# A change to a kernel

A Trainium2 kernel in Tile. Each change is traced through the code before it is run; then its result is given, and at the end why.

## The inputs

From the reference program:

~~~python
D_MODEL = 2048
BATCH = 1
SEQ = 256
DEPTH = 1
CHUNK = 64
Q_BLOCK = 128
N_MEM = 256
EPS = 1e-6
D_FF = 5504
MLA_HEADS = 8
QK_NOPE = 128
QK_ROPE = 64
V_HEAD = 128
Q_LORA = 512
KV_LORA = 256
ROPE_THETA = 10000.0
RWKV_HEADS = 16
RWKV_HEAD = 64
RWKV_WIDTH = RWKV_HEADS * RWKV_HEAD
DECAY_LORA = 64
A_LORA = 64
GATE_LORA = 128
LNX_EPS = 64e-5
MEM_HEADS = 4
MEM_HEAD = 256
N_BRANCH = 2
MLA_COLS = Q_LORA + KV_LORA + QK_ROPE
RWKV_COLS = 3 * RWKV_WIDTH + DECAY_LORA + A_LORA + GATE_LORA
GATE_COLS = N_BRANCH * D_MODEL
IN_COLS = MLA_COLS + RWKV_COLS + GATE_COLS
kernel_name = 'hybrid_mla_rwkv7_gated_macaron_layer'
~~~

The reference program's inputs, by name, type and shape:

~~~text
x: float32 [1, 256, 2048]
mem: float32 [1, 256, 2048]
positions: int32 [1, 256]
n_ffn1_pre: float32 [1, 2048]
n_ffn1_post: float32 [1, 2048]
w_ffn1_gate: float32 [1, 2048, 5504]
w_ffn1_up: float32 [1, 2048, 5504]
w_ffn1_down: float32 [1, 5504, 2048]
n_mix_pre: float32 [1, 2048]
n_mix_post: float32 [1, 2048]
w_in: float32 [1, 2048, 8256]
b_gate: float32 [1, 4096]
n_q_lat: float32 [1, 512]
w_uq: float32 [1, 512, 1536]
n_kv_lat: float32 [1, 256]
w_ukv: float32 [1, 256, 2048]
w_oa: float32 [1, 1024, 2048]
mu_shift: float32 [1, 3328]
w0: float32 [1, 1024]
w_w2: float32 [1, 64, 1024]
a0: float32 [1, 1024]
w_a2: float32 [1, 64, 1024]
w_g2: float32 [1, 128, 1024]
k_k: float32 [1, 1024]
k_a: float32 [1, 1024]
r_k: float32 [1, 16, 64]
lnx_w: float32 [1, 1024]
lnx_b: float32 [1, 1024]
w_ob: float32 [1, 1024, 2048]
w_o: float32 [1, 2048, 2048]
n_x_pre: float32 [1, 2048]
n_x_post: float32 [1, 2048]
n_mem: float32 [1, 2048]
w_cq: float32 [1, 2048, 1024]
w_ckv: float32 [1, 2048, 2048]
w_co: float32 [1, 1024, 2048]
n_ffn2_pre: float32 [1, 2048]
n_ffn2_post: float32 [1, 2048]
w_ffn2_gate: float32 [1, 2048, 5504]
w_ffn2_up: float32 [1, 2048, 5504]
w_ffn2_down: float32 [1, 5504, 2048]
~~~

## The kernel

This version passes the check below. Parts that the changes do not touch are left out, as marked.

~~~python
import math
from contextlib import ExitStack, contextmanager
import numpy as np
import concourse.bass as bass
import concourse.tile as tile
from concourse import mybir
from concourse.masks import make_identity
from concourse._compat import with_exitstack
F32 = mybir.dt.float32
F32R = mybir.dt.float32r
I32 = mybir.dt.int32
AF = mybir.ActivationFunctionType
# ... lines 13 to 15 left out
P = 128
D = 2048
T = 256
NT = T // P
KD = D // P
DFF = 5504
KF = DFF // P
# ... lines 23 to 27 left out
SKEW = 4
# ... lines 29 to 46 left out
NC = T // CHUNK
GP = 4
HEADS_G = 2 * GP
PAIRS = 2 * GP
# ... lines 51 to 56 left out
def _constants():
# ... lines 58 to 60 left out
    before = np.where(a[None, :] < 32, b[:, None] < a[None, :] % 32, b[:, None] <= a[None, :] % 32)
    out["gram"] = np.concatenate([before, np.roll(before, 32, axis=1)], axis=1).astype(np.float32)
# ... lines 63 to 68 left out
class Passage:
    def __init__(self, L, gain, spill=None):
        self.L, self.gain, self.spill = L, gain, spill
        self.wide = spill is not None
        self.h = L.hpool.tile([P, KD, 2, T], F32R, tag="hT", name="hT", bufs=1)
        flat = self.h.rearrange("p k a t -> p (k a t)")
        at = lambda i: flat[:, KD * T + i * WT : KD * T + (i + 1) * WT]
        self.slots = [(at(0), at(1)), (at(2), at(3))]
        self.ss = [L.stat.tile([P, 4], F32, tag="ss", name="ss") for _ in range(NT)]
        self.r, self.late = [], []
        self.row = L.lazy_row(lambda: self.r)
        self.parts = self.steps()
    def enter(self):
        self.manual = self.L.tc.manual_schedule(engines={mybir.EngineType.PE})
        self.manual.__enter__()
    def go(self, n):
        for _ in range(n):
            next(self.parts)
    def end(self):
        for _ in self.parts:
            pass
        self.manual.__exit__(None, None, None)
    def transposes(self, t, c, out):
        L = self.L
        s = slice(c * 512, (c + 1) * 512)
        self.moved = self.update(t, s)
        if c > 1:
            L.after(self.moved, self.tiled)
# ... lines 97 to 100 left out
    def squares(self, c, prev):
        L = self.L
        for t in range(NT):
            L.after(L.sumsq(L.X[:, t, c * 512 : (c + 1) * 512], self.ss[t][:, c : c + 1]), prev)
    def tile(self, t, c):
        L = self.L
        ts = slice(t * P, (t + 1) * P)
        pool, tag = (L.pst, "tr") if c == 0 else (L.pss, "sm")
        pts = [pool.tile([P, 2, P], F32, tag=tag, name="tr") for _ in range(2)]
        self.transposes(t, c, lambda j: pts[j % 2][:, j // 2, :])
        for j in range(4):
            k = 4 * c + j
            self.cast, self.tiled = L.split(
                pts[j % 2][:, j // 2, :], self.h[:, k, 0, ts], self.h[:, k, 1, ts], L.col(self.gain, k))
    def both(self, c):
        L = self.L
        pts = [L.pst.tile([P, 2, T], F32, tag="tr", name="tr") for _ in range(2)]
# ... lines 118 to 123 left out
    def steps(self):
# ... lines 125 to 134 left out
        if self.wide:
            self.tile(1, 1)
            for f in self.late:
                L.after(f(), self.moved)
# ... lines 139 to 148 left out
class Layer:
    def __init__(self, ctx, tc, a):
# ... lines 151 to 174 left out
        self.first = lambda: nc.scalar.activation(out=warm, in_=self.mhalf, func=AF.Copy, scale=self.mhalf)
# ... lines 176 to 178 left out
        for _ in range(SPIN):
# ... lines 180 to 193 left out
    def c(self, name, rows=P):
        o = 0
        for n, w in CST.items():
            if n == name:
                return self.cst[:rows, o : o + w]
# ... lines 199 to 217 left out
    def weave(self, hot, first, fill, second):
        at = {0: first, 1: second}
        def run(i, g):
            with self.priority(at[i]):
                v = next(g, None)
                at[i] = self.tc.cur_priority
            return v
        with self.tc.manual_schedule(engines={mybir.EngineType.PE}):
            owed = 0.0
            while (want := run(0, hot)) is not None:
                while (not want()) if callable(want) else owed < want:
                    got = run(1, fill)
                    if got is None:
                        break
                    owed += got
                owed = 0.0
            while run(1, fill) is not None:
                pass
    def after(self, ins, prev):
        same = ins.ins.engine == prev.ins.engine
        kind = mybir.DependencyClass.NoSync if same else mybir.DependencyClass.Sync
        self.tc.add_manual_dep(
            ins.ins, prev.ins.name, mybir.DependencyInfo(kind, mybir.DependencyReason.DATA), reason="order")
    def weights(self, w, nk, c0, n, feed=None, still=False, parts=False):
        nc = self.nc
        kt = WT // n
        for k in range(0, nk, kt):
            m = min(kt, nk - k)
            raw = self.wraw.tile([P, WT], F32, tag="wraw", name="wraw")
            if k in self.extra:
                hi, lo = self.extra.pop(k)
# ... lines 249 to 255 left out
            for j, stop in zip(cuts, cuts[1:]):
# ... lines 257 to 259 left out
                e = slice(j * n, (j + step) * n)
                early = feed is not None and k + j == 0
                load = (nc.scalar if early else nc.sync).dma_start(out=raw[:, e], in_=src[:, e])
                if parts and not early:
                    if feed is not None and k + j in (1, 2):
                        self.after(load, self.last_load)
# ... lines 266 to 268 left out
                with self.ahead(self.lead):
                    cast = self.last_cast = nc.scalar.copy(out=hi[:, e], in_=raw[:, e])
                    self.last_split = nc.vector.tensor_sub(
                        out=lo[:, e], in0=raw[:, e], in1=hi[:, e].bitcast(F32))
                prev = self.hold.pop(0) if self.hold else None
                if prev is not None:
                    self.after(cast, prev)
# ... lines 276 to 285 left out
    def lin_ch(self, *args):
        for _ in self.lin_ch_steps(*args):
            pass
    def lin_ch_steps(self, w, nk, c0, n, x, evac, feed=None, before=0, parts=False, spare=False):
# ... lines 290 to 292 left out
        ps = [pool.tile([P, 2, T], F32, tag=tag, name="mm") for _ in range(nt)]
        held = []
        def one(t, k, hi, lo):
            ts = slice(t * P, (t + 1) * P)
            for j in range(nt):
                s = slice(j * P, (j + 1) * P)
# ... lines 299 to 301 left out
        for k, hi, lo in self.weights(w, nk, c0, n, feed, True, parts):
            if k < before:
                held.append((k, hi, lo))
                one(0, k, hi, lo)
                yield k
                if k == before - 1:
# ... lines 308 to 311 left out
            for j in range(nt):
                s = slice(j * P, (j + 1) * P)
# ... lines 314 to 321 left out
        for j in range(nt):
            y = self.tmp.tile([P, T], F32, tag="half", name="half", bufs=2)
            low, tokens = self.plain(ps[j][:, 1, :], y)
            high, _ = self.plain(ps[j][:, 0, :], y)
            nc.scalar.copy(out=tokens, in_=low)
            nc.vector.tensor_add(tokens, tokens, high)
            evac(j, y)
    def lin_tok(self, *args):
        for _ in self.lin_tok_steps(*args):
            pass
    def lin_tok_steps(self, w, nk, c0, n, xh, xl, evac, skew=0, passage=None, before=0):
# ... lines 333 to 336 left out
        ps = [self.psm.tile([P, n], F32, tag="mm", name="mm") for _ in range(NT)]
# ... lines 338 to 345 left out
        for k, hi, lo in self.weights(w, nk, c0, n):
            if k < before:
                held.append((k, hi, lo))
                step(0, *held[-1])
                yield k
                if k == before - 1:
# ... lines 352 to 356 left out
            if k >= nk - skew:
                if passage is not None and not held:
                    passage.enter()
                held.append((k, hi, lo))
# ... lines 361 to 366 left out
        if passage is not None:
            evac(0, ps[0])
            held = [h for h in held if h[0] >= extra + 4] + [h for h in held if h[0] < extra + 4]
            for i, h in enumerate(held):
# ... lines 371 to 408 left out
    def lazy_row(self, r):
        made = []
        def get():
            if not made:
                made.append(self.row(r() if callable(r) else r))
# ... lines 414 to 419 left out
    def split(self, src, hi, lo, g=None):
# ... lines 421 to 423 left out
        return (
            nc.scalar.activation(out=hi, in_=src, func=AF.Copy, scale=g),
            nc.vector.scalar_tensor_tensor(
                out=lo, in0=src, scalar=g, in1=hi.bitcast(F32), op0=ALU.mult, op1=ALU.subtract))
    def transposed(self, src, hi, lo, gain, t, k0):
        nc = self.nc
        m = src.shape[-1] // P
        pt = self.pst.tile([P, m, P], F32, tag="tr", name="tr")
        for j in range(m):
            nc.tensor.transpose(pt[:, j, :], src[:, j * P : (j + 1) * P], self.ident)
        s = slice(t * P, (t + 1) * P)
        if isinstance(hi, list):
            self.split(pt, hi[t][:, k0 : k0 + m, :], lo[t][:, k0 : k0 + m, :])
            return
        if gain is None:
            self.split(pt, hi[:, k0 : k0 + m, s], lo[:, k0 : k0 + m, s])
            return
        for j in range(m):
            self.split(pt[:, j, :], hi[:, k0 + j, s], lo[:, k0 + j, s], self.col(gain, k0 + j))
    def pre_norm(self, gain, update):
        nc = self.nc
        h = self.hpool.tile([P, KD, 2, T], F32R, tag="hT", name="hT", bufs=1)
        hi, lo = h[:, :, 0, :], h[:, :, 1, :]
        ss = [self.stat.tile([P, 4], F32, tag="ss", name="ss") for _ in range(NT)]
        for c in range(4):
            s = slice(c * 512, (c + 1) * 512)
            pts = [self.pst.tile([P, 2, T], F32, tag="tr", name="tr") for _ in range(2)]
# ... lines 451 to 463 left out
    def pre_norm_input(self, srcT, gain, pool, squares, order=False):
        nc = self.nc
        h = pool.tile([P, KD, 2, T], F32R, tag="hT", name="hT", bufs=1)
# ... lines 467 to 472 left out
        def feed(k0, m):
# ... lines 474 to 477 left out
            if k0 and order:
                self.after(load, self.last_load)
            self.last_load = load
            while pending:
                pending.pop()()
# ... lines 483 to 485 left out
            if k0 + m == g + 4:
                pending.append(lambda x=self.xraw: square(g, x))
                if g == KD - 4:
                    pending.pop()()
# ... lines 490 to 505 left out
    def post_norm(self, lin, post, half, gain=None, spill=None):
        nc = self.nc
        y = self.hpool.tile([P, NT, D], F32, tag="big", name="y")
        ss = [self.stat.tile([P, 4], F32, tag="ss", name="ss") for _ in range(NT)]
        before = self.last_split
        r, late = {}, []
        passage = None
        def update(t, s, shared=False):
            x = self.X[:, t, s]
            if late and t == 1:
                late.pop()()
            if shared:
                nc.scalar.activation(out=y[:, t, s], in_=y[:, t, s], func=AF.Copy, scale=r[t])
# ... lines 519 to 522 left out
        for c in range(4):
# ... lines 524 to 527 left out
            s = slice(c * 512, (c + 1) * 512)
            self.after(nc.sync.dma_start(out=g, in_=post[:, s].partition_broadcast(P)), before)
            def evac(t, ps):
# ... lines 531 to 536 left out
                if passage is not None and passage.wide and t == 1:
                    passage.late.append(gained)
                elif passage is None and c == 3 and t == 1:
                    late.append(gained)
# ... lines 541 to 544 left out
    def ffn(self, normed, wg, wu, wd, post, *after):
        nc = self.nc
        passage = normed if isinstance(normed, Passage) else None
        h, row, *feed = (passage.h, passage.row) if passage else normed
        with self.tc.tile_pool(name="hid", bufs=1) as hid:
            mh = hid.tile([P, KF, T], F32R, tag="mh", name="mh")
            ml = hid.tile([P, KF, T], F32R, tag="ml", name="ml")
            def evacs(c0):
# ... lines 553 to 559 left out
                def ev_up(j, ps):
                    k = c0 // P + j
                    nc.vector.tensor_mul(gate[j], ps, gate[j])
                    self.split(gate[j], mh[:, k, :], ml[:, k, :])
                return ev_gate, ev_up
            for c0 in range(0, DFF, 256):
                n = min(256, DFF - c0)
                ev_gate, ev_up = evacs(c0)
                if c0 == 0 and passage is not None:
                    both = (self.lin_ch_steps(wg, KD, c0, n, h, ev_gate, before=4),
                            self.lin_ch_steps(wu, KD, c0, n, h, ev_up, before=4))
                    for steps in both:
                        for _ in zip(range(4), steps):
                            pass
                    passage.go(2)
                    for steps in both:
                        next(steps)
                    passage.end()
                    for k in range(4, KD + 4, 4):
                        for steps in both:
                            for _ in zip(range(4), steps):
                                pass
                    continue
                if c0 == 0:
                    third, ev_third = evacs(256)
                    both = (self.lin_ch_steps(wg, KD, 0, n, h, ev_gate, feed[0], parts=True),
                            self.lin_ch_steps(wu, KD, 0, n, h, ev_up, parts=True),
                            self.lin_ch_steps(wg, KD, 256, n, h, third, parts=True, spare=True))
                    for i, m in enumerate((1, 1, 2, 4, 4, 4)):
                        for steps in both:
                            if i == 5 and steps is both[2]:
                                feed[2]()
                            for _ in zip(range(m), steps):
                                pass
                    for steps in both:
                        for _ in steps:
                            pass
                    self.lin_ch(wu, KD, 256, n, h, ev_third)
# ... lines 598 to 603 left out
                self.lin_ch(wg, KD, c0, n, h, ev_gate)
                self.lin_ch(wu, KD, c0, n, h, ev_up)
            return self.post_norm(
                lambda c, ev, passage: self.lin_tok(
                    wd, KF, c * 512, 512, mh, ml, ev, (7 if passage else SKEW) * (c == 3), passage),
                post, True, *after)
    def rope_tables(self, tp):
# ... lines 611 to 614 left out
        self.after(nc.scalar.dma_start(out=self.inv, in_=self.a["inv"]), self.last_split)
        nc.scalar.dma_start(out=pi, in_=self.a["positions"])
        pf = tp.tile([P, NT], F32, name="pf")
        self.after(nc.vector.tensor_copy(out=pf, in_=pi), self.last_lo)
# ... lines 619 to 637 left out
    def rope(self, pool, x1, x2, o1, o2, t):
# ... lines 639 to 641 left out
        bc = lambda tb: tb[:, t, :].unsqueeze(1).broadcast_to(shape)
        cos, sin = bc(self.cos), bc(self.sin)
# ... lines 644 to 651 left out
    def latent_norm(self, pool, ps, r, n, hi, lo, gain, t):
# ... lines 653 to 659 left out
        nc.scalar.activation(out=cn[:, :n], in_=ps, func=AF.Copy, scale=q)
        self.transposed(cn[:, :n], hi, lo, gain, t, 0)
    def softmax(self, pool, sc, scale):
# ... lines 663 to 667 left out
        nc.vector.tensor_scalar_mul(mx, mx, -scale)
        p = pool.tile([P, 256], F32, tag="p", name="p", bufs=3)
        nc.scalar.activation(out=p[:, :n], in_=sc, func=AF.Exp, bias=mx, scale=scale, accum_out=sm)
# ... lines 671 to 673 left out
    def mla_latents(self, mp, pool, normed):
        nc, w_in = self.nc, self.a["w_in"]
        h, r = normed.h, normed.r
# ... lines 677 to 683 left out
        steps = self.lin_tok_steps(
            w_in, KD, 0, 512, h[:, :, 0], h[:, :, 1],
            lambda t, ps: self.latent_norm(mp, ps, r, 512, self.cqh, self.cql, "n_q_lat", t), before=BEFORE)
        for n in (5, BEFORE - 1, 2):
            for _ in zip(range(n), steps):
                pass
            normed.go(1)
        normed.end()
        self.rope_tables(pool)
        self.rw_columns(mp)
        for _ in steps:
            pass
        def ev(t, ps):
# ... lines 697 to 704 left out
            for j in range(2):
                q = slice(j * 64, j * 64 + 64)
                nc.scalar.copy(out=self.krT[q, j, t * P : (t + 1) * P], in_=pt[q])
        self.lin_tok(w_in, KD, 512, 320, h[:, :, 0], h[:, :, 1], ev)
    def mla_heads(self, pool):
# ... lines 710 to 714 left out
        for c in range(4):
            psk = [self.psm.tile([P, T], F32, tag="mm", name="mm") for _ in range(2)]
            psv = [self.psm.tile([P, T], F32, tag="mm", name="mm") for _ in range(2)]
            for k, hi, lo in self.weights(a["w_ukv"], 2, c * 512, 512):
# ... lines 719 to 722 left out
                for j in range(2):
                    s = slice(j * 256, j * 256 + P)
# ... lines 725 to 728 left out
                for t in range(NT):
                    s = slice(t * P, (t + 1) * P)
# ... lines 731 to 741 left out
        for c in range(4):
            def ev(t, ps):
# ... lines 744 to 752 left out
                s = slice(t * P, (t + 1) * P)
                nc.scalar.copy(out=self.qnT[:, 2 * c : 2 * c + 2, s], in_=pt[:, :2, :])
                nc.vector.tensor_copy(out=self.qrT[:, c, s], in_=pt[:, 2, :])
            self.lin_tok(a["w_uq"], 4, c * 384, 384, self.cqh, self.cql, ev)
    def mla_attend(self, pool):
# ... lines 758 to 762 left out
        scale = 192.0 ** -0.5
        for h in range(8):
            pt = self.pst.tile([P, 3, P], F32, tag="tr", name="tr")
            for qb in range(NT):
                n = (qb + 1) * P
                s = slice(qb * P, (qb + 1) * P)
# ... lines 769 to 773 left out
                p = self.softmax(pool, sc[:, :n], scale)
# ... lines 775 to 779 left out
            vs = slice(h * P, (h + 1) * P)
# ... lines 781 to 783 left out
    def rw_columns(self, pool):
# ... lines 785 to 792 left out
        ):
            so, n = COLS[src]
            self.after(nc.vector.tensor_scalar(
# ... lines 796 to 802 left out
    def shifted(self, pool, out, ps, row, mu, omu):
# ... lines 804 to 806 left out
        nc.scalar.activation(out=out, in_=x, func=AF.Copy, scale=omu)
        nc.vector.scalar_tensor_tensor(
            out=out[:, 1:], in0=x[:, : T - 1], scalar=mu, in1=out[:, 1:], op0=ALU.mult, op1=ALU.add)
    def rw_proj_rk(self, *args):
        for _ in self.rw_proj_rk_steps(*args):
            pass
        return self.rk
    def rw_proj_rk_steps(self, pool, normed, g, k=None, between=()):
        h, row = normed.h, normed.row
# ... lines 816 to 819 left out
        for dst, base, nm in ((k, 1856, "k"), (r, 832, "r")):
            if dst is r:
                yield from between
            for sl in range(2):
                def ev(j, ps):
                    p = 2 * sl + j
                    self.shifted(pool, dst[:, p, :], ps, row, self.col("mu_" + nm, g * GP + p), self.col2("omu_" + nm, g * GP + p))
                for _ in self.lin_ch_steps(w_in, KD, base + g * 512 + sl * 256, 256, h, ev):
                    yield 2 * CH_US
        self.rk = r, k
    def rw_proj_lora(self, pool, normed):
        h, row = normed.h, normed.row
# ... lines 832 to 834 left out
        def ev(j, ps):
# ... lines 836 to 840 left out
            else:
                nc.scalar.activation(out=dst, in_=dst, func=AF.Tanh, scale=0.5)
                nc.vector.tensor_scalar(out=dst, in0=dst, scalar1=0.5, scalar2=0.5, op0=ALU.mult, op1=ALU.add)
        self.lin_ch(self.a["w_in"], KD, 3904, 256, h, ev)
# ... lines 845 to 848 left out
    def rw_proj_v(self, mp, pool, normed):
        h, r = normed.h, normed.r
# ... lines 851 to 858 left out
        for c in range(2):
            s = slice(c * 512, (c + 1) * 512)
            mu = self.gp.tile([P, 512], F32, tag="g", name="g")
            nc.sync.dma_start(out=mu, in_=self.a["mu_v"][:, s].partition_broadcast(P))
            def ev(t, ps):
                cur = mp.tile([P, 512], F32, tag="hn", name="vc", bufs=2)
                prev = pool.tile([P, 512], F32, tag="vp", name="vp", bufs=2)
                nc.scalar.activation(out=cur, in_=ps, func=AF.Copy, scale=r[t])
                nc.gpsimd.dma_start(out=self.vraw[1 + t * P : 1 + (t + 1) * P, s], in_=cur)
                nc.gpsimd.dma_start(out=prev, in_=self.vraw[t * P : (t + 1) * P, s])
                def shift(t=t, s=s, mu=mu):
                    self.after(nc.vector.tensor_sub(prev, prev, cur), self.last_split)
                    nc.vector.tensor_mul(prev, prev, mu)
                    nc.vector.tensor_add(prev, prev, cur)
                    nc.gpsimd.dma_start(out=self.vsh[t * P : (t + 1) * P, s], in_=prev)
                self.later.append(shift)
            for k in self.lin_tok_steps(self.a["w_in"], KD, 2880 + c * 512, 512, h[:, :, 0], h[:, :, 1], ev):
                if k == 12:
                    self.do_later()
    def rw_alloc(self, pool):
        self.pad(pool, 384)
        self.ar = pool.tile([P, 2, NC, GP, 64], F32, tag="ar", name="ar")
        self.bk = pool.tile([P, 2, NC, GP, 64], F32, tag="bk", name="bk")
        self.wc = pool.tile([P, NC, PAIRS], F32, tag="wc", name="wc")
        self.osc = self.dram.tile([T, 1024], F32, name="osc")
    def rw_prep(self, pool, g, bon, ready):
# ... lines 885 to 895 stand in the diff
            for j in range(2):
                p = 2 * p2 + j
                for x in range(2):
                    q = slice(x * 64, (x + 1) * 64)
                    with self.hot():
                        nc.tensor.matmul(
                            pl[x][:, j, :], ww[q, p * P : (p + 1) * P], self.twa[q], start=True, stop=True)
            for j in range(2):
                p = 2 * p2 + j
                for x, (dst, bias) in enumerate(((lw, "hw0"), (ta, "ha0"))):
                    nc.scalar.activation(
                        out=dst[:, p, :], in_=pl[x][:, j, :], func=AF.Tanh,
                        bias=self.col2(bias, g * GP + p), scale=0.5)
        scan = pool.tile([P, NC, CHUNK], F32, tag="ww", name="scan", bufs=2)
        nc.gpsimd.memset(scan, 1.0)
        nc.gpsimd.memset(scan[:, :, 0:1], 0.0)
        scan = scan.rearrange("q c s -> q (c s)")
        yield ready
        r, k = self.rk
        for p in range(GP):
            nc.scalar.activation(out=kk[:, p, :], in_=k[:, p, :], func=AF.Copy, scale=self.col("k_k", g * GP + p))
# ... lines 917 to 921 left out
        sq = p4("sq")
        nc.scalar.activation(out=sq, in_=kk, func=AF.Square)
# ... lines 924 to 926 left out
        for t in range(NT):
            for p in range(GP):
                with self.hot():
                    nc.tensor.matmul(
                        ssp[:, t, :], sq[:, p, t * P : (t + 1) * P], sel[:, p, :],
# ... lines 932 to 936 left out
        x = pool.tile([P, NT, GP, P], F32, tag="p4", name="bych", bufs=6)
# ... lines 938 to 943 left out
        for p2 in range(GP // 2):
# ... lines 945 to 950 left out
            behind(nc.vector.scalar_tensor_tensor(
                out=kk[:, 2 * p2 : 2 * p2 + 2, :], in0=kk[:, 2 * p2 : 2 * p2 + 2, :], scalar=-1.0, in1=ps,
                op0=ALU.mult, op1=ALU.mult))
        kf, rk = p4("kf"), p4("rk")
        for p in range(GP):
            pg = g * GP + p
            nc.scalar.activation(
                out=kf[:, p, :], in_=ta[:, p, :], func=AF.Identity, scale=self.col2("hka", pg),
                bias=self.col2("omhka", pg))
        nc.scalar.activation(out=ta, in_=ta, func=AF.Copy, scale=-0.5, bias=-0.5)
        for p in range(GP):
            nc.scalar.activation(
                out=rk[:, p, :], in_=r[:, p, :], func=AF.Copy, scale=self.col("r_k", g * GP + p))
        yield 2.6
        behind(nc.vector.tensor_mul(k, k, kf))
        yield 2.6
        behind(nc.vector.tensor_mul(ta, ta, kk))
        yield 2.6
        behind(nc.vector.tensor_mul(rk, rk, k))
        yield 5.2
        for t in range(NT):
            pb = self.pss.tile([P, HEADS_G], F32, tag="sm", name="pb")
            for p in range(GP):
                with self.hot():
                    nc.tensor.matmul(
                        pb, rk[:, p, t * P : (t + 1) * P], sel[:, p, :], start=(p == 0), stop=(p == GP - 1))
# ... lines 977 to 982 stand in the diff
        nc.gpsimd.memset(e1[:, :, :, 0:1], 1.0)
        nc.scalar.activation(out=e1[:, :, :, 1:], in_=v4(lw), func=AF.Exp)
        nc.scalar.activation(out=e2, in_=lw, func=AF.Exp, scale=-1.0)
        arv = self.ar[:, g].rearrange("q c p (x s) -> q p c x s", x=2)
        bkv = self.bk[:, g].rearrange("q c p (x s) -> q p c x s", x=2)
        for out, x, y in (
            (bkv[:, :, :, g, :], v4(ta), v4(e2)), (bkv[:, :, :, 1 - g, :], v4(k), v4(e2)),
            (arv[:, :, :, g, :], v4(kk), e1[:, :, :, 0:CHUNK]), (arv[:, :, :, 1 - g, :], v4(r), e1[:, :, :, 1:]),
        ):
            behind(nc.vector.tensor_mul(out, x, y))
            yield 2.6
        nc.vector.tensor_copy(
            out=self.wc[:, :, g * GP : (g + 1) * GP].rearrange("q c p -> q p c"), in_=e1[:, :, :, CHUNK])
    def half(self, i):
        return slice(64 * i, 64 * i + 64)
    def role(self, i, x, g):
        o = 64 * i + 32 * (x ^ g)
        return slice(o, o + 32)
    def rw_gram(self, G):
# ... lines 1002 to 1006 left out
        for cc in range(NC // 2):
            ps, pt = tiles(self.pss, "sm", "gr"), tiles(self.pst, "tr", "bt")
            for e, p, g, h in units:
                q = self.half(h)
                nc.tensor.matmul(
                    ps[g][self.half(h ^ g), e, p, :], self.bk[q, g, 2 * cc + e, p, :],
                    self.ar[q, g, 2 * cc + e, p, :], start=True, stop=True)
            for e, p, g, h in units:
                q = self.half(h)
                nc.tensor.matmul(
                    pt[g][self.half(h ^ g), e, p, :], self.bk[q, g, 2 * cc + e, p, :], self.ident[q, q],
                    start=True, stop=True)
            for g in range(2):
# ... lines 1020 to 1022 left out
                nc.scalar.copy(out=self.bk[:, g, 2 * cc : 2 * cc + 2], in_=pt[g])
            yield 2.6
    def rw_inverse(self, pool, G):
# ... lines 1026 to 1028 left out
        LT = pool.tile([2 * nb, C, C], F32, tag="p4", name="LT", bufs=6)
        TT = pool.tile([2 * nb, C, C], F32, tag="p4", name="TT", bufs=6)
        tm = pool.tile([2 * nb, C, C], F32, tag="p4", name="tm", bufs=6)
# ... lines 1032 to 1055 left out
    def rw_values(self, pool, c):
        uv = pool.tile([P, PAIRS, 64], F32, tag="uv", name="uv", bufs=3)
        for g in range(2):
            for i in range(2):
# ... lines 1060 to 1063 left out
                if c < 3:
                    self.after(load, self.small)
        return uv
    def rw_chain(self, pool, G):
        nc = self.nc
        units = [(j, g, h) for j in range(GP) for g in range(2) for h in range(2)]
        block = lambda rows, c, j, g, cols: G[rows, g, c // 2, c % 2, j, cols]
        role, half = self.role, self.half
        ones = lambda g: slice(GP * g, GP * g + GP)
# ... lines 1073 to 1075 left out
        self.last_o = []
        copies = (nc.scalar.copy, nc.vector.tensor_copy)
        def from_values(c, uv):
            po = both(self.pss, "sm", "po")
            for j, g, h in units:
                rows = role(h ^ g, 1, g)
                nc.tensor.matmul(
                    po[g][half(h ^ g), j, :], block(rows, c, j, g, slice(0, 64)), uv[rows, GP * g + j, :],
# ... lines 1084 to 1088 left out
        for c in range(NC):
            uv = uvs[c]
            if c + 2 < NC:
                uvs.append(self.rw_values(pool, c + 2))
            if S is not None:
                for j, g, h in units:
                    rows = half(h)
                    nc.tensor.matmul(
                        po[g][half(h ^ g), j, :], self.ar[rows, g, c, j, :], S[rows, GP * g + j, :], start=False,
                        stop=(j == GP - 1))
            rhs = pool.tile([P, PAIRS, 64], F32, tag="ww", name="rhs", bufs=2)
            for g, copy in enumerate(copies):
# ... lines 1101 to 1104 left out
            for j, g, h in units:
                rows = role(h ^ g, 0, g)
                nc.tensor.matmul(
                    pu[rows, GP * g + j, :], block(rows, c, j, g, role(0, 0, g)), rhs[rows, GP * g + j, :],
                    start=True, stop=True)
            for g, copy in enumerate(copies):
                for i in range(2):
                    rows = role(i, 0, g)
                    solved = copy(out=uv[rows, ones(g)], in_=pu[rows, ones(g)])
                    if c == 0:
                        self.after(solved, (self.last_cast, self.last_split)[g])
            if c == NC - 1:
                self.last_S = solved
            yield 2.2
            if c < NC - 1:
                pn = both(self.pst, "tr", "pn")
                for j, g, h in units:
                    rows = half(h ^ g)
                    nc.tensor.matmul(
                        pn[g][half(h), j, :], self.bk[rows, g, c, j, :], uv[rows, GP * g + j, :],
# ... lines 1125 to 1130 left out
                else:
                    for g in range(2):
                        nc.vector.tensor_add(Sn[:, ones(g)], S[:, ones(g)], pn[g])
                    self.last_S = nc.vector.tensor_mul(Sn, Sn, w)
            for j, g, h in units:
                rows = role(h ^ g, 0, g)
                nc.tensor.matmul(
                    po[g][role(h ^ g, 1, g), j, :], block(rows, c, j, g, role(0, 1, g)), uv[rows, GP * g + j, :],
# ... lines 1139 to 1144 left out
                    a = i * 512 + g * 256
                    last = nc.gpsimd.dma_start(
                        out=self.osc[c * CHUNK : (c + 1) * CHUNK, a : a + 256],
                        in_=o[role(i, 1, g), ones(g)].rearrange("q p v -> q (p v)"))
            self.last_o.append(last)
            if c < NC - 1:
                S = Sn
                yield 1.4
                po = from_values(c + 1, uvs[c + 1])
    def rw_scale(self, pool, t, h, bon, behind):
        nc, a = self.nc, self.a
        cs = slice(h * 512, (h + 1) * 512)
        ts = slice(t * P, (t + 1) * P)
        H = HEADS_G
        rows = pool.tile([P, 2, 512], F32, tag="p4", name="lnx", bufs=6)
        for j, n in enumerate(("lnx_w", "lnx_b")):
            self.after(nc.gpsimd.dma_start(out=rows[:, j, :], in_=a[n][:, cs].partition_broadcast(P)), behind)
        ab = pool.tile([P, 2, 512], F32, tag="p4", name="ab", bufs=6)
        self.after(nc.gpsimd.dma_start(out=ab[:, 1, :], in_=self.vsh[ts, cs]), behind)
        def arithmetic():
# ... lines 1165 to 1175 stand in the diff
    def rw_group_norm(self, pool, t, ab):
        nc = self.nc
        H = HEADS_G
        ovs = []
        for h in range(2):
            ov = pool.tile([P, 2, 512], F32, tag="p4", name="ov", bufs=6)
            nc.gpsimd.dma_start(out=ov[:, 0, :], in_=self.osc[t * P : (t + 1) * P, h * 512 : (h + 1) * 512])
            ovs.append(ov)
        heads = lambda ov, j: ov[:, j, :].rearrange("p (h v) -> p h v", v=64)
        bc = lambda x: x.unsqueeze(2).broadcast_to([P, H, 64])
# ... lines 1186 to 1213 stand in the diff
    def gate_steps(self, pool, normed, c, use):
        nc = self.nc
        h, r = normed.h, normed.r
        b = self.gp.tile([P, 512], F32, tag="g", name="g")
        nc.sync.dma_start(out=b, in_=self.a["b_gate"][:, c * 512 : (c + 1) * 512].partition_broadcast(P))
        def ev(t, ps):
            x = pool.tile([P, 512], F32, tag="hn", name="gt", bufs=2)
            nc.vector.scalar_tensor_tensor(out=x, in0=ps, scalar=r[t], in1=b, op0=ALU.mult, op1=ALU.add)
            nc.scalar.activation(out=x, in_=x, func=AF.Tanh, scale=0.5)
            use(t, x)
        for _ in self.lin_tok_steps(self.a["w_in"], KD, 4160 + c * 512, 512, h[:, :, 0], h[:, :, 1], ev):
            yield TOK_US
    def out_a(self, *args):
        for _ in self.out_a_steps(*args):
            pass
    def out_a_steps(self, ya, blocks=range(4)):
        for c in blocks:
            s = slice(c * 512, (c + 1) * 512)
            for _ in self.lin_tok_steps(
# ... lines 1233 to 1235 left out
    def mix(self, normed, xsp):
# ... lines 1237 to 1239 left out
        with tc.tile_pool(name="mixp", bufs=1) as mp:
# ... lines 1241 to 1243 left out
            with tc.tile_pool(name="mla", bufs=1) as pool:
                self.mla_latents(mp, pool, normed)
                self.rw_proj_lora(mp, normed)
                self.rw_proj_v(mp, pool, normed)
# ... lines 1248 to 1250 left out
                rk = self.rw_proj_rk(mp, normed, 0)
            with tc.tile_pool(name="rwkv", bufs=1) as pool:
                bon = mp.tile([P, NT, 2 * PAIRS], F32, name="bon")
# ... lines 1254 to 1256 left out
                zh, zl, found = [], [], set()
                def z_tiles(where, *tags):
                    for x, tag in zip((zh, zl), tags):
                        x.append(where.tile([P, 8, P], F32R, tag=tag, name="z"))
                def fill():
                    k = self.ar[:, 1].rearrange("q c p x -> q (c p x)")[:, : GP * T].rearrange("q (p t) -> q p t", p=GP)
                    yield from self.rw_proj_rk_steps(mp, normed, 1, k, self.out_a_steps(ya, range(1)))
# ... lines 1264 to 1266 left out
                    for c in range(8):
                        s = slice(c % 4 * 512, (c % 4 + 1) * 512)
                        def use0(t, x):
                            nc.vector.scalar_tensor_tensor(
                                out=ya[:, t, s], in0=x, scalar=1.0, in1=ya[:, t, s], op0=ALU.add, op1=ALU.mult)
                        def use1(t, x):
                            nc.gpsimd.dma_start(out=t1d[t * P : (t + 1) * P, s], in_=x)
                        yield from self.gate_steps(mp, normed, c, use0 if c < 4 else use1)
                def rwkv():
                    yield from self.rw_prep(pool, 0, bon, 0.0)
                    yield from self.rw_prep(pool, 1, bon, lambda: "rk" in found)
                    yield lambda: "ya" in found
                    yield 2.0
                    G = self.hpool.tile([P, 2, NC // 2, 2, GP, 64], F32, tag="big", name="G")
                    tc.cur_priority = base
                    yield from self.rw_gram(G)
                    self.rw_inverse(pool, G)
                    E2, ab, scale, norm = E, {}, {}, {}
                    def low(f, *args):
                        nonlocal E2
                        with self.priority(E2):
# ... lines 1288 to 1330 stand in the diff
                self.lead = LEAD
# ... lines 1332 to 1337 stand in the diff
                        t1 = pool.tile([P, 2, 512], F32, tag="p4", name="t1", bufs=6)
                        nc.gpsimd.dma_start(out=t1[:, 0, :], in_=t1d[t * P : (t + 1) * P, s])
                        m = t1[:, 1, :]
                        nc.vector.scalar_tensor_tensor(
# ... lines 1342 to 1358 stand in the diff
    def xattn(self, m, xsp):
        nc, a, tc = self.nc, self.a, self.tc
        with tc.tile_pool(name="xat", bufs=1) as pool:
            squares = pool.tile([P, 2, 8, T], F32, tag="oT", name="squares")
            squares = squares.rearrange("p a k t -> p (a k) t")
            mem, feed = self.pre_norm_input(a["memT"], "n_mem", pool, squares)
            mr, mrow = self.square_stats(squares)
            todo = [lambda k=k: feed(k, 4) for k in range(0, KD, 4)] + [mr, int, mrow]
            update = self.mix_out(*m, xsp, lambda: todo and todo.pop(0)())
            kT = pool.tile([P, 8, T], F32, name="kT")
            v = pool.tile([P, NT, 1024], F32, name="xv")
            def kv(h):
                self.lin_ch(a["w_ckv"], KD, h * 512, 256, mem,
                            lambda j, ps: nc.vector.tensor_mul(kT[:, 2 * h + j, :], ps, mrow()))
                self.lin_tok(a["w_ckv"], KD, h * 512 + 256, 256, mem[:, :, 0], mem[:, :, 1],
                             lambda t, ps: nc.scalar.activation(
                                 out=v[:, t, h * 256 : (h + 1) * 256], in_=ps, func=AF.Copy, scale=mr()[t]))
            for h in range(2):
                kv(h)
            base = tc.cur_priority
            with self.priority(base + 1000):
                for h in range(2, 3):
                    kv(h)
                after = tc.cur_priority
            hq, _, row = self.pre_norm("n_x_pre", update)
            tc.cur_priority = after
            o = pool.tile([P, 2, 8, T], F32R, tag="oT", name="oT")
            def query(h):
                q = pool.tile([P, 2, T], F32, tag="q", name="q", bufs=4)
                self.lin_ch(a["w_cq"], KD, h * 256, 256, hq,
                            lambda j, ps: nc.vector.tensor_mul(q[:, j, :], ps, row()))
                return q
            def attend(h, q):
# ... lines 1392 to 1402 left out
                for j in range(2):
                    po = self.pss.tile([P, T], F32, tag="sm", name="xo")
                    for m in range(NT):
                        vs = slice(h * 256 + j * P, h * 256 + (j + 1) * P)
# ... lines 1407 to 1410 left out
            qs.append(query(2))
            attend(1, qs[1])
            qs.append(query(3))
# ... lines 1414 to 1416 left out
            return self.post_norm(
                lambda c, ev, passage: self.lin_tok(
                    a["w_co"], 8, c * 512, 512, o[:, 0], o[:, 1], ev, 8 * (c == 3), passage),
                a["n_x_post"], False, "n_ffn2_pre")
    def store(self, update):
        for t in range(NT):
            for c in range(4):
                s = slice(c * 512, (c + 1) * 512)
# ... lines 1425 to 1427 left out
def layer(ctx: ExitStack, tc, a):
    L = Layer(ctx, tc, a)
    def load(i):
        t, s = i // 2, slice(i % 2 * 1024, (i % 2 + 1) * 1024)
        L.after(tc.nc.sync.dma_start(out=L.X[:, t, s], in_=a["x"][t * P : (t + 1) * P, s]), L.last_split)
    squares = L.hpool.tile([P, KD, T], F32, tag="big", name="squares")
    h, feed = L.pre_norm_input(a["xT"], "n_ffn1_pre", L.hpool, squares, True)
    stats, row = L.square_stats(squares)
    normed = (h, row, feed, load, stats)
    xsp = L.dram.tile([T, D], F32, name="xsp")
    passage = L.ffn(normed, a["w_ffn1_gate"], a["w_ffn1_up"], a["w_ffn1_down"], a["n_ffn1_post"], "n_mix_pre", xsp)
    passage = L.xattn(L.mix(passage, xsp), xsp)
    L.store(L.ffn(passage, a["w_ffn2_gate"], a["w_ffn2_up"], a["w_ffn2_down"], a["n_ffn2_post"]))
_WEIGHTS = (
    "w_ffn1_gate", "w_ffn1_up", "w_ffn1_down", "w_in", "w_uq", "w_ukv", "w_oa", "w_w2", "w_a2", "w_g2", "w_ob",
    "w_o", "w_cq", "w_ckv", "w_co", "w_ffn2_gate", "w_ffn2_up", "w_ffn2_down",
)
_CUTS = {
    "w_ffn1_gate": 256, "w_ffn1_up": 256, "w_ffn1_down": 512, "w_uq": 384, "w_ukv": 512, "w_oa": 512, "w_ob": 512,
    "w_in": [512, 320] + [256] * 8 + [512] * 2 + [256] + [512] * 8,
    "w_o": 512, "w_cq": 256, "w_ckv": 256, "w_co": 512, "w_ffn2_gate": 256, "w_ffn2_up": 256, "w_ffn2_down": 512,
# ... lines 1449 to 1451 left out
def _tiles(w, cuts, moving):
# ... lines 1453 to 1455 left out
    for i, n in enumerate(cuts):
        kt = WT // n
        order = np.arange(n).reshape(-1, 2).T.reshape(-1) if moving(i, n) else np.arange(n)
        for k in range(0, nk, kt):
            out.append(w[k * P : (k + kt) * P, c0 + order].reshape(-1, P, n).transpose(1, 0, 2).reshape(-1))
# ... lines 1461 to 1463 left out
def _layout(inputs):
    f = lambda n: np.ascontiguousarray(np.asarray(inputs[n]))
    arr = {"x": f("x")[0], "mem": f("mem")[0], "positions": f("positions")[0].reshape(NT, P).T}
    for n in ("x", "mem"):
        arr[n + "T"] = arr[n].T.reshape(KD, P, T).transpose(1, 0, 2)
# ... lines 1469 to 1477 left out
    arr["w_ob"] = arr["w_ob"][heads]
    for n in ("w_g2", "lnx_w", "lnx_b"):
# ... lines 1480 to 1483 left out
    for n in COLS:
        v = {"mu_r": mu[:1024], "mu_k": mu[1024:2048], "mu_wa": mu[3072:3200], "mu_g": mu[3200:3328]}.get(n)
        v = f(n)[0].reshape(-1) if v is None else v
        cols.append(v.reshape(-1, P).T)
# ... lines 1488 to 1504 left out
~~~

## The check

Each version is built for the chip and then run in the instruction-level simulator with its race detector on. The run must end, and the outputs must be finite and agree with the reference within bounds. A version can fail by a data race, a semaphore race, a deadlock, NaN or inf, wrong values, a read of memory that it has not written, or a refusal by the build. The simulator fills memory that was never written with NaN and refuses most reads of bytes that still belong to an earlier tile. Tile gives a tile its slot at its first write; tiles of one tag take their slots in the order in which the code first writes them, while other ready work may be reordered; a deadlock over slots is found when the kernel is built.

## Change 1, to the kernel above

~~~diff
--- before.py
+++ after.py
@@ -885,11 +885,17 @@
         nc, a = self.nc, self.a
         p4 = lambda nm: pool.tile([P, GP, T], F32, tag="p4", name=nm, bufs=6)
         behind = lambda ins: self.after(ins, self.last_split)
-        ww = pool.tile([P, 512], F32, tag="ww", name="ww", bufs=2)
-        cs = slice(g * 512, (g + 1) * 512)
-        nc.gpsimd.dma_start(out=ww[:64], in_=a["w_w2"][:, cs])
-        self.small = nc.gpsimd.dma_start(out=ww[64:], in_=a["w_a2"][:, cs])
-        yield 8.0
+        def small(g):
+            ww = pool.tile([P, 512], F32, tag="ww", name="ww", bufs=2)
+            cs = slice(g * 512, (g + 1) * 512)
+            nc.gpsimd.dma_start(out=ww[:64], in_=a["w_w2"][:, cs])
+            self.small = nc.gpsimd.dma_start(out=ww[64:], in_=a["w_a2"][:, cs])
+            return ww
+        if g == 0:
+            ww = small(0)
+            yield 8.0
+        else:
+            ww = self.ww
         lw, ta, kk = p4("lw"), p4("ta"), p4("kk")
         for p2 in range(GP // 2):
             pl = (self.pss.tile([P, 2, T], F32, tag="sm", name="lora"), self.pst.tile([P, 2, T], F32, tag="tr", name="lora"))
@@ -977,6 +983,8 @@
             for h in range(2):
                 o = (h ^ g) * PAIRS + GP * g
                 nc.vector.tensor_copy(out=bon[:, t, o : o + GP], in_=pb[:, h * GP : (h + 1) * GP])
+        if g == 0:
+            self.ww = small(1)
         e1 = pool.tile([P, GP, NC, CHUNK + 1], F32, tag="e1", name="e1")
         e2 = p4("e2")
         v4 = lambda x: x.rearrange("q p (c s) -> q p c s", s=CHUNK)
@@ -1165,11 +1173,12 @@
             v = ab[:, 1, :].rearrange("p (h v) -> p h v", v=64)
             scaled = nc.vector.tensor_mul(
                 v, v, bon[:, t, h * H : (h + 1) * H].unsqueeze(2).broadcast_to([P, H, 64]))
-            self.after(scaled, self.last_S)
+            self.after(scaled, self.last_split if t == 0 else self.last_S)
             nc.vector.tensor_add(ab[:, 1, :], ab[:, 1, :], rows[:, 1, :])
+            yield ab
             pg = self.psm.tile([P, 512], F32, tag="mm", name="pg")
             nc.tensor.matmul(pg, self.sg[:, ts], self.wg2[:, cs], start=True, stop=True)
-            self.after(nc.vector.tensor_mul(ab[:, 0, :], rows[:, 0, :], pg), self.last_S)
+            self.after(nc.vector.tensor_mul(ab[:, 0, :], rows[:, 0, :], pg), self.last_split)
             nc.vector.tensor_mul(ab[:, 1, :], ab[:, 1, :], pg)
             yield ab
         return arithmetic()
@@ -1186,28 +1195,25 @@
         yield
         var, self.normed = [], []
         for ov in ovs:
-            behind = self.last_S if t == 0 else self.last_split
+            behind = self.last_split
             o, sq = heads(ov, 0), heads(ov, 1)
             mean = self.stat.tile([P, H], F32, tag="gm", name="gm")
             var.append(self.stat.tile([P, H], F32, tag="gv", name="gv"))
             self.after(nc.vector.tensor_reduce(out=mean, in_=o, axis=AX.X, op=ALU.add), behind)
             nc.vector.tensor_scalar_mul(mean, mean, 1.0 / 64)
             nc.vector.tensor_sub(o, o, bc(mean))
-            if t:
-                yield
-                self.after(nc.vector.tensor_mul(sq, o, o), self.last_split)
-            else:
-                nc.vector.tensor_mul(sq, o, o)
+            yield
+            self.after(nc.vector.tensor_mul(sq, o, o), self.last_split)
             nc.vector.tensor_reduce(out=var[-1], in_=sq, axis=AX.X, op=ALU.add)
             nc.vector.tensor_scalar(
                 out=var[-1], in0=var[-1], scalar1=1.0 / 64, scalar2=LNX_EPS, op0=ALU.mult, op1=ALU.add)
             nc.gpsimd.tensor_tensor(out=var[-1], in0=var[-1], in1=self.mhalf.broadcast_to([P, H]), op=ALU.pow)
             yield
         for h, ov in enumerate(ovs):
-            behind = self.last_S if t == 0 else self.last_split
             o = heads(ov, 0)
-            self.after(nc.vector.tensor_mul(o, o, bc(var[h])), behind)
-            nc.vector.tensor_mul(ov[:, 0, :], ov[:, 0, :], ab[t, h][:, 0, :])
+            self.after(nc.vector.tensor_mul(o, o, bc(var[h])), self.last_split)
+            yield
+            self.after(nc.vector.tensor_mul(ov[:, 0, :], ov[:, 0, :], ab[t, h][:, 0, :]), self.last_split)
             nc.vector.tensor_add(ov[:, 0, :], ov[:, 0, :], ab[t, h][:, 1, :])
             self.normed.append(ov[:, 0, :])
             yield
@@ -1288,43 +1294,44 @@
                             v = f(*args)
                             E2 = tc.cur_priority
                         return v
-                    def behind_chunk(n):
-                        if n == 1:
-                            self.wg2 = pool.tile([P, 1024], F32, tag="p4", name="wg2", bufs=6)
-                            self.after(nc.gpsimd.dma_start(out=self.wg2, in_=a["w_g2"]), self.last_o[0])
-                        if n in (1, 7):
-                            for h in range(2):
-                                scale[n // 7, h] = self.rw_scale(pool, n // 7, h, bon, self.last_o[n - 1])
-                        if n == 3:
-                            for h in range(2):
-                                ab[0, h] = next(scale[0, h])
-                        if n == 4:
-                            norm[0] = self.rw_group_norm(pool, 0, ab)
-                        if n in (4, 5, 6):
-                            for _ in range(1 + (n > 4)):
-                                next(norm[0])
-                        if n == 7:
+                    def load_wg2():
+                        self.wg2 = pool.tile([P, 1024], F32, tag="p4", name="wg2", bufs=6)
+                        self.after(nc.gpsimd.dma_start(out=self.wg2, in_=a["w_g2"]), self.last_o[0])
+                    def scales(t, h):
+                        scale[t, h] = self.rw_scale(pool, t, h, bon, self.last_o[-1])
+                    def scaled(t, h):
+                        ab[t, h] = next(scale[t, h])
+                    def norms(t):
+                        norm[t] = self.rw_group_norm(pool, t, ab)
+                        next(norm[t])
+                    def z_first(t, h):
+                        if t == h == 0:
                             z_tiles(mp, "r", "k")
-                            for h in range(2):
-                                self.transposed(self.normed[h], zh, zl, None, 0, 4 * h)
-                    seen = 0
+                        self.transposed(self.normed[h], zh, zl, None, t, 4 * h)
+                    tasks = [(1, load_wg2), (1, scales, 0, 0), (1, scales, 0, 1)]
+                    tasks += [(3, scaled, 0, h) for h in (0, 0, 1, 1)] + [(4, norms, 0)]
+                    tasks += [(5, lambda: next(norm[0]))] * 4 + [(6, lambda: next(norm[0]))] * 4
+                    tasks += [(7, z_first, 0, 0), (7, z_first, 0, 1), (7, scales, 1, 0), (7, scales, 1, 1)]
+                    def do():
+                        _, f, *args = tasks.pop(0)
+                        low(f, *args)
                     for want in self.rw_chain(pool, G):
-                        if len(self.last_o) > seen:
-                            seen = len(self.last_o)
-                            low(behind_chunk, seen)
                         yield want
+                        if tasks and len(self.last_o) >= tasks[0][0]:
+                            do()
+                    while tasks:
+                        do()
                     tc.cur_priority = E2
-                    norm[1] = self.rw_group_norm(pool, 1, ab)
-                    next(norm[1])
+                    norms(1)
+                    for h in (0, 0, 1, 1):
+                        scaled(1, h)
+                        yield 2.6
+                    for us in (2.6, 2.6, 2.6, 2.6, 1.9, 1.9, 1.9, 3.0):
+                        next(norm[1])
+                        yield us
+                    z_tiles(pool, "ar", "bk")
                     for h in range(2):
-                        ab[1, h] = next(scale[1, h])
-                    for us in (10.0, 2.6, 2.6, 2.6, 2.6, 2.6):
-                        yield us
-                        next(norm[1])
-                    z_tiles(pool, "ar", "bk")
-                    yield 3.0
-                    for h in range(2):
-                        self.transposed(self.normed[h], zh, zl, None, 1, 4 * h)
+                        z_first(1, h)
                         yield 3.0 - h
                 self.lead = FIRST
                 self.weave(rwkv(), C, fill(), B)
@@ -1332,6 +1339,7 @@
                 tc.cur_priority = E + 20000
                 m2 = self.hpool.tile([P, KD, 2, T], F32R, tag="hT", name="mT", bufs=1)
                 mh, ml = m2[:, :, 0], m2[:, :, 1]
+                self.merged = []
                 for c in range(4):
                     s = slice(c * 512, (c + 1) * 512)
                     def ev(t, ps):
@@ -1342,17 +1350,29 @@
                             out=m, in0=t1[:, 0, :], scalar=1.0, in1=ps, op0=ALU.add, op1=ALU.mult)
                         nc.vector.tensor_add(m, m, ya[:, t, s])
                         nc.vector.tensor_scalar_mul(m, m, 0.5)
-                        self.transposed(m, mh, ml, None, t, 4 * c)
-                    for _ in self.lin_tok_steps(a["w_ob"], 8, c * 512, 512, zh, zl, ev, before=4 * (c == 0)):
-                        pass
+                        self.merged.append(lambda c=c: self.transposed(m, mh, ml, None, t, 4 * c))
+                    with tc.manual_schedule(engines={mybir.EngineType.PE}):
+                        for i, _ in enumerate(
+                                self.lin_tok_steps(a["w_ob"], 8, c * 512, 512, zh, zl, ev, before=4 * (c == 0))):
+                            self.turn_merged(i)
         return mh, ml
+    def turn_merged(self, i):
+        if i in (5, 8) and self.merged:
+            self.merged.pop(0)()
     def mix_out(self, mh, ml, xsp, filling):
         nc, a = self.nc, self.a
         self.X = self.hpool.tile([P, NT, D], F32, tag="big", name="X")
         for t in range(NT):
             self.after(nc.sync.dma_start(out=self.X[:, t, :], in_=xsp[t * P : (t + 1) * P, :]), self.last_mm)
         def lin(c, ev, _):
-            for i, _ in enumerate(self.lin_tok_steps(a["w_o"], KD, c * 512, 512, mh, ml, ev, SKEW * (c == 3))):
+            steps = enumerate(self.lin_tok_steps(a["w_o"], KD, c * 512, 512, mh, ml, ev, SKEW * (c == 3)))
+            if c == 0:
+                with self.tc.manual_schedule(engines={mybir.EngineType.PE}):
+                    for i, _ in steps:
+                        self.turn_merged(i)
+                        if i == 8:
+                            break
+            for i, _ in steps:
                 if c and i % 8 == 0:
                     filling()
         return self.post_norm(lin, a["n_mix_post"], False)
~~~

### Trace

1. The hunks in order.
 - `rw_prep`, start: the `ww` tile (tag `ww`, bufs 2) and its two DMAs move into `small(g)`. For g=1 the tile comes from `self.ww`, and that call's `yield 8.0` goes.
 - `rw_prep`, after `bon`: `self.ww = small(1)` when g is 0.
 - `rw_scale`: one more `yield ab`, and two order edges move to `last_split` (the first of them only for t=0).
 - `rw_group_norm`: edges move to `last_split`, with more yields.
 - `rwkv`: `behind_chunk` becomes a task list over tags `p4`, `r`, `k`.
 - `mix`: the transposes of `m` into `mh`/`ml` are queued in `self.merged`, and the PE gets a manual order.
 - `turn_merged` is new, and `mix_out` drains the queue in its c=0 pass.

2. Does the early `small(1)` upset tag `ww`? Old first writes: ww0, scan0, ww1, scan1. In the new text `small(0)` and the g=0 `scan` memset come first, then `small(1)`, then the g=1 `scan`. The order is the same. ww1 needs the slot of ww0, whose last readers are the lora matmuls `pl[x][:, j, :], ww[q, ...]`, traced earlier. Both halves `ww[:64]` and `ww[64:]` are written under `self.ww` before `ww = self.ww`. `rw_prep(pool, 0, ...)` is exhausted by `yield from` before g=1 starts, so the attribute exists. `self.small` stays set before `self.after(load, self.small)`. This closes.

3. Count `rw_scale`. `arithmetic()` now yields twice, once after the add of `rows[:, 1, :]` and once after the products with `pg`. For t=0 the tasks hold `for h in (0, 0, 1, 1)`, two calls per h. For t=1 the loop `for h in (0, 0, 1, 1): scaled(1, h)` does the same. Both yields hand over the same `ab`, so `ab[t, h]` is finished before the group norm reads it.

4. Count `rw_group_norm`. One bare `yield`, two per `ov` in the first loop (4), two per `ov` in the second (4): nine. For t=0, `norms(0)` takes 1 and the tasks take 4 and 4: nine. The ninth comes after the second `self.normed.append`. For t=1, `norms(1)` takes 1 and the tuple of delays has 8 entries: nine. `self.normed` is reset on the generator's second resume. For t=1 that is after `z_first(0, 0)` and `z_first(0, 1)`, because `while tasks: do()` empties the list first.

5. Could a task run too early? The role slices are 32 rows, so four chunks cover 128 tokens. `norms(0)` has threshold 4 and loads `self.osc[0:128]`, chunks 0 to 3, whose DMAs are already traced and counted in `last_o`. `scales` reads `self.last_o[-1]` at threshold 1, when the list is not empty. `load_wg2` is the first task, and the first matmul on `self.wg2` is at the second call of `scaled(0, 0)`. Scalings of t=1 precede its norms. This closes.

6. Slots of `p4`, bufs 6. In the t=0 part: wg2, lnx, ab, lnx, ab are five, `ov` is the sixth, and the second `ov` takes a slot that an `lnx` leaves. All four `scaled` tasks precede `norms(0)`, so that is free. For t=1: wg2, two lnx, two ab, one ov make six. The second ov DMA is traced by `norms(1)` before `scaled(1, h)`. Is that a cycle? The scaled work needs `ab`, `rows`, `bon`, `wg2` and a PSUM tile, whose loads all come earlier on the Pool queue. None of it needs the second ov, so `lnx` of h=0 is freed. The old code also had this order, and the dependencies themselves show no loop.

7. Are the moved edges safe? `self.after(..., self.last_split)` names an instruction already traced on VectorE, so it only adds a same-engine order. The data order of `v`, `pg`, `o` comes from tile accesses, which Tile synchronises. The edges to `last_S` were ordering hints, not a source of data. No backward edge arises.

8. z tiles. `z_tiles(mp, "r", "k")` runs at `t == h == 0`, before either t=0 transpose, and fills `zh[0]`, `zl[0]`. `z_tiles(pool, "ar", "bk")` runs before `z_first(1, h)`, after the chain. In `transposed`, `hi[t]` exists each time. `z_first` covers k0 = 0 and 4 for both t, all 8 tiles.

9. The queued lambda. `m` and `t` are locals of one `ev` call, and `c=c` is bound at creation, so each closure keeps its own tile, row block and column. Eight closures arise: two for each of four c. Popping is first in, first out.

10. Are all eight popped in time? For c=1 the queue starts with (0,t0), (0,t1). `turn_merged` pops at `i in (5, 8)`. i = 8 needs a ninth yield of `lin_tok_steps`. The tail of that generator is left out. With a ninth yield, each of c=1..3 pops two, and `mix_out` pops the last two at 5 and 8 (it has 16 k steps). Without it, three closures would be lost and `mh`/`ml` read unwritten. One indirect sign: `filling` is called at `i % 8 == 0` for c=1..3, with seven tasks including the spacer `int`. At sixteen yields only six calls happen, and the listed `mrow` is never reached. At seventeen the list is used up. That points to more than sixteen yields but does not prove it.

11. Timing of the last two with the ninth yield. They write k tiles 12 to 15 for t=0 and t=1. In `mix_out` c=0 they are traced after i=5 and i=8. The first readers are the w_o matmuls of k=12. Earlier k tiles were turned during w_ob. The `break` at i == 8 leaves the same enumerate to continue, so no weight step is lost.

12. Those last two read `m`, half of a `p4` tile of pool `rwkv`, after that pool's `with` block closed. Does another tile take the bytes first? `xattn` opens `xat`, but its `squares` and `mem` tiles are first written by `feed`, which runs only when `if c and i % 8 == 0` holds, after c=0. A release depends on all accessors of a tile, and these transposes are accessors. Whether the builder accepts an access after the pool's exit is not shown. No printed line makes it fail, and the transposes do not need any `xat` tile, so no cycle shows.

13. `p4` during w_ob: t1 tiles of two pending pairs plus the pair being made are four, against six slots with wg2 and the ov tiles done. PE manual order: pops follow the matmuls that precede them in text, and each transpose needs only the earlier evacuation. `mT` in tag `hT`, bufs 1, follows the old h, whose readers are all traced before. This closes.

14. Weighing. Counts, slots and order edges agree. The riskiest new access is the read of `m` in `mix_out` after the `rwkv` pool is closed. Second is the ninth yield, whose lines are left out. An unwritten read would follow if it were missing. The forecast is a pass with that reserve.

Verdict before the run: it passes the check (chance of passing: 66 in 100).

### Result

The version passed the check. It also gave the right result on a Trainium2 chip.

## Why change 1 passed

A near version read memory that it had not written, or went out of bounds:

~~~text
RuntimeError: Attempt to read data for sbuf tensor mT_11152 (id: 911) accessed memory that's potentially conflicting with
  - hT_5366 (line 73, id: 401)
~~~

From that version to this one:

~~~diff
--- before.py
+++ after.py
@@ -1351,5 +1351,5 @@
                         nc.vector.tensor_add(m, m, ya[:, t, s])
                         nc.vector.tensor_scalar_mul(m, m, 0.5)
-                        self.merged.append(lambda: self.transposed(m, mh, ml, None, t, 4 * c))
+                        self.merged.append(lambda c=c: self.transposed(m, mh, ml, None, t, 4 * c))
                     with tc.manual_schedule(engines={mybir.EngineType.PE}):
                         for i, _ in enumerate(
~~~

The place most easily broken is the delayed transpose. `ev` no longer transposes `m` at once. It appends a closure that `turn_merged` runs later, mostly in the next pass of `for c in range(4)` and, for the end of c=3, in `mix_out`. Python looks up a free loop variable when the closure runs, and this rule decides the case. `lambda c=c:` stores the column block at creation. `m` and `t` are local to each `ev` call, so they need no binding.

The near version differs only by `lambda:`. There, a closure made in pass 0 and popped in pass 1 writes `mT` from k tile 4*1 = 4 instead of 0, and later ones shift likewise. Those of c=3 still write tiles 12 to 15, because c stays 3 after the loop. So at least the t=1 part of k tiles 0 to 3 is never written. Whether t=0 of pass 0 escapes depends on whether the ninth yield comes before or after the evacuation, which is left out.

The message fits: a read of `mT` met bytes still held by `hT`, the tile of the same tag `hT` with `bufs=1`. The matmul over `w_o` in `mix_out` is the likely reader. With `c=c` all 16 k tiles are written for both t before their first read.

The trace in hindsight. The forecast was right. Step 9 decided it: it names `c=c` as what keeps each closure's column. Step 14 nevertheless ranks the read of `m` after the pool's exit as the riskiest access, while the near run failed on the binding.

Step 13 is false in "two pending pairs plus the pair being made are four". Three pairs of one tile per t would be six. With both pops made in each pass, the old pair is gone before the next evacuation, so at most two tiles wait.

Step 10 rested on the left-out tail of `lin_tok_steps`. The pass supports a ninth yield: with only eight yields in each w_ob pass, c=1..3 pop one closure each and `mix_out` pops two, which leaves 8 - 5 = 3 closures unrun. Steps 10 and 11 also take for granted that two closures are left for `mix_out`. That holds only if the ninth yield comes before the evacuation; if it comes after, pass 0 already pops one and only one is left. Step 12 left open whether the builder accepts an access after the pool's exit; the result settles that for this kernel.

To carry over. When a change queues closures inside a loop and runs them in a later pass, check for each captured name whether it is rebound before the closure runs, and that every closure is popped before the first read of what it writes.
